# A change to a kernel

A Trainium2 kernel in Tile. Each change is traced through the code before it is run; then its result is given, and at the end why.

## The inputs

From the reference program:

~~~python
D_MODEL = 1024
BATCH = 1
SEQ = 512
DEPTH = 2
N_Q_HEADS = 8
N_KV_HEADS = 2
HEAD_DIM = 64
ATTN_WIDTH = N_Q_HEADS * HEAD_DIM
KV_WIDTH = N_KV_HEADS * HEAD_DIM
WINDOW = 128
ATTN_BLOCK = 128
GMLP_GROUPS = 4
GMLP_GROUP_DIM = 128
GMLP_WIDTH = GMLP_GROUPS * GMLP_GROUP_DIM
CHUNK = 128
SPLITS = (ATTN_WIDTH, KV_WIDTH, KV_WIDTH, ATTN_WIDTH,
          GMLP_WIDTH, GMLP_WIDTH, GMLP_WIDTH, D_MODEL, D_MODEL)
IN_WIDTH = sum(SPLITS)
ALPHA = (2 * DEPTH) ** 0.25
BETA = (8 * DEPTH) ** -0.25
LN_EPS = 1e-5
NSA_HEADS = 8
NSA_GROUPS = 2
NSA_HPG = NSA_HEADS // NSA_GROUPS
CMP_LEN = 32
CMP_STRIDE = 16
CMP_HIDDEN = 256
SEL_BLK = 64
N_SEL = 16
WINDOW_2 = 512
DSA_HEADS = 8
DSA_KV_RANK = 128
IDX_HEADS = 8
IDX_DIM = 64
DSA_TOPK = 256
DIFF_HEADS = 8
DIFF_DIM = 64
D_FF = 4 * D_MODEL
NUM_BUCKETS = 32
MAX_DISTANCE = 128
REL_HEADS = NSA_HEADS + DSA_HEADS
QBLK = 128
N_EVEN = (DEPTH + 1) // 2
N_ODD = DEPTH // 2
ALPHA_2 = (2 * DEPTH) ** 0.25
BETA_2 = (8 * DEPTH) ** -0.25
def setup_inputs(seed=0):
    out = dict(first_inputs(seed))
    for name, value in second_inputs(seed + 1).items():
        if name != "x":
            out[name + "_2"] = value
    return out
def setup_inputs(seed=0):
    import zlib
    import numpy as np
    out = dict(_drawn_inputs(seed))
    spreads = {}
    factors = {'b_in': 8.0,
     'attn_sinks': 8.0,
     'gmlp_ln_g': 8.0,
     'gmlp_ln_b': 8.0,
     'w_spatial': 2.811,
     'b_spatial': 8.0,
     'ada_b_2': 3.633,
     'nsa_pe_k_2': 8.0,
     'nsa_w1_k_2': 3.494,
     'nsa_w2_k_2': 3.588,
     'dsa_kv_norm_2': 8.0,
     'diff_subln_2': 8.0}
    for name, (base, spread) in spreads.items():
        noise = np.random.default_rng([zlib.crc32(name.encode()), seed]).standard_normal(out[name].shape)
        drawn = base * np.exp(spread * noise) if base else spread * noise
        out[name] = __import__('jax').numpy.asarray(drawn.astype(out[name].dtype))
    for name, factor in factors.items():
        out[name] = (out[name] * factor).astype(out[name].dtype)
    return out
~~~

## The kernel

This version passes the check below. Parts that the changes do not touch are left out, as marked.

~~~python
import math
from contextlib import ExitStack
from types import SimpleNamespace
import numpy as np
import concourse.bass as bass
from concourse import mybir
from concourse.masks import make_identity
F32 = mybir.dt.float32
F32R = mybir.dt.float32r
BF16 = mybir.dt.bfloat16
AF = mybir.ActivationFunctionType
ALU = mybir.AluOpType
AX = mybir.AxisListType
PSUM = bass.MemoryType.PSUM
DRAM = bass.MemoryType.DRAM
P = 128
S = 512
NT = S // P
D = 1024
KD = D // P
ALPHA = 4.0 ** 0.25
EPS = 1e-5
NEG = 1e30
def _c(a):
    return np.ascontiguousarray(a)
def fpack(w):
    k, c = w.shape
    return _c(w.reshape(k // P, P, c // P, P).transpose(2, 1, 0, 3).reshape(c // P, P, k))
def bpack(wa, wg):
    def one(w):
        return w.reshape(4, P, -1, P).transpose(2, 1, 0, 3).reshape(-1, P, 512)
    return _c(np.concatenate([one(wa), one(wg)], 2))
def tpack(w, n=512):
    k, c = w.shape
    return _c(w.reshape(k // 256, 2, P, c // n, n).transpose(3, 0, 2, 1, 4).reshape(-1, P, 2 * n))
def cols(v):
    v = v.reshape(-1, P)
    return _c(v.T)
# ... lines 39 to 48 left out
        gates = np.concatenate([np.arange(P) + P * c + b for c in range(8) for b in (2816, 3840)])
# ... lines 50 to 79 left out
    ik = w[:, 2456:2520]
# ... lines 81 to 103 left out
def bucket_table():
    n = np.arange(640) - 127
    nf = np.maximum(n, 1).astype(np.float32)
    large = 16 + (np.log(nf / np.float32(16)) / np.float32(math.log(8)) * np.float32(16)).astype(np.int32)
    b = np.where(n < 16, n, np.minimum(large, 31))
    t = np.zeros((33, 640), np.float32)
    t[:32] = (np.arange(32)[:, None] == b) & (n >= 0)
    t[32] = np.where(n < 0, NEG, 0.0)
    return t
class Ctx:
    def __init__(g, ctx, tc, A):
        nc = tc.nc
        g.tc, g.nc, g.A = tc, nc, A
        pool = lambda name, bufs, **k: ctx.enter_context(tc.tile_pool(name=name, bufs=bufs, **k))
        g.const = pool("const", 1)
        g.xp = pool("xp", 1)
        g.rawp = pool("raw", RAW)
        g.k8p = pool("k8", 12)
        g.t2p = pool("t2", 20)
        g.sm = pool("sm", 2)
        g.dr = pool("dr", 1, space=DRAM)
        g.psp = pool("ps", 8, space=PSUM)
        g.sides, g.pend = [], []
        g.plan, g.taken, g.raws, g.parts = [], 0, {}, {}
    def psum(g):
        return g.psp.tile([P, 512], F32, tag="ps", name="ps")
    def t2(g, shape=(P, 512), dtype=F32, name="t2"):
        return g.t2p.tile(list(shape), dtype, tag="t2", name=name)
    def k8(g, shape, dtype=F32, name="k8"):
        return g.k8p.tile(list(shape), dtype, tag="k8", name=name)
    def small(g, shape, name, bufs=2):
        return g.sm.tile([P] + list(shape), F32, tag=name, name=name, bufs=bufs)
    def _load(g, j):
        if j < len(g.plan) and j not in g.raws:
            ap, whole = g.plan[j]
            n = ap.shape[-1]
            r = g.rawp.tile([P, 1024], F32, tag="raw", name="raw")
            g.nc.sync.dma_start(r[:, :n], ap)
            g.raws[j] = (r, n, whole)
    def _split(g, j):
        if j < len(g.plan) and j not in g.parts:
            g._load(j)
            r, n, whole = g.raws[j]
            if whole:
                g.parts[j] = r
                return
            t = g.k8([P, 2, 1024], F32R, name="hl")
            g.nc.scalar.copy(t[:, 0, :n], r[:, :n])
            g.nc.vector.tensor_tensor(t[:, 1, :n], r[:, :n], t[:, 0, :n].bitcast(F32), op=ALU.subtract)
            g.parts[j] = t
    def take(g, ap, ahead=2):
        j = g.taken
        want = g.plan[j][0]
        assert (want.tensor.name, want.offset) == (ap.tensor.name, ap.offset), (j, want, ap)
        g.taken += 1
        for i in range(j, j + ahead + 1):
            g._split(i)
        for i in range(j, j + ahead + RAW):
            g._load(i)
        g.raws.pop(j)
        return g.parts.pop(j)
    def prefetch(g, n):
        g._split(g.taken + n)
    def spawn(g, gen, rate):
        s = [gen, rate, 0.0]
        g.sides.append(s)
        return s
    def tick(g, cost):
        for s in list(g.sides):
            s[2] = min(s[2] + cost * s[1], 4.0)
            while s[2] > 0:
                c = next(s[0], None)
                if c is None:
                    g.sides.remove(s)
                    break
                if c is BLOCKED:
                    s[2] = 0.0
                    break
                s[2] -= c
    def until(g, s, done):
        while s in g.sides and not done():
            if next(s[0], None) is None:
                g.sides.remove(s)
    def join(g, s, also=0.0):
        while s in g.sides:
            c = next(s[0], None)
            if c is None:
                g.sides.remove(s)
                break
            assert c is not BLOCKED
            if also:
                others = [o for o in g.sides if o is not s]
                keep, g.sides = g.sides, others
                g.tick(c * also)
                g.sides = [o for o in keep if o is s or o in g.sides]
RAW = 4
BLOCKED = "blocked"
MM = 0.216
class Later:
    def __init__(self):
        self.n, self.ev = 0, {}
    def at(self, delay, fn):
        self.ev.setdefault(self.n + delay, []).append((delay, fn))
    def step(self):
        c = 0.05
        todo = self.ev.pop(self.n, [])
        i = 0
        while i < len(todo):
            c += todo[i][1]() or 0.0
            todo += self.ev.pop(self.n, [])
            i += 1
        self.n += 1
        return c
    def run(self, units):
        for u in units:
            if u is BLOCKED:
                yield self.step() if self.ev else BLOCKED
                continue
            self.at(0, lambda: u(self))
            yield self.step()
        while self.ev:
            yield self.step()
def m3(g, out, ah, al, bh, bl, start, stop):
    mm = g.nc.tensor.matmul
    mm(out, ah, bh, start=start, stop=False)
    mm(out, ah, bl, start=False, stop=False)
    mm(out, al, bh, start=False, stop=stop)
def group(g, w, x, kc=KD, base=0, ps=None, cols=slice(0, S), xk=None):
    ps = g.psum() if ps is None else ps
    w4 = w[:, :, base:base + kc * P].rearrange("p a (k m) -> p a k m", k=kc)
    xk = xk or (lambda k: (x[:, 0, k], x[:, 1, k]))
    for k in range(kc):
        xh, xl = xk(k)
        m3(g, ps[:, cols], w4[:, 0, k], w4[:, 1, k], xh[:, cols], xl[:, cols], k == 0, k == kc - 1)
        if k % 2:
            g.tick(6 * MM * (cols.stop - cols.start) / S)
    return ps
def first_groups(g, aps, x, evacs):
    ws, pss = [], [g.psum() for _ in aps]
    for j, ap in enumerate(aps):
        ws.append(g.take(ap, 1))
        group(g, ws[j], x, ps=pss[j], cols=slice(0, 256))
        if g.pend:
            g.pend.pop(0)()
    while g.pend:
        g.pend.pop(0)()
    for j in range(len(aps)):
        group(g, ws[j], x, ps=pss[j], cols=slice(256, 512))
        evacs[j](pss[j])
def starting_groups(g, aps, x, evacs, feed):
    feed(0)
    ws, pss = [g.take(ap, 0) for ap in aps], [g.psum() for _ in aps]
    for k2 in range(KD // 2):
        if k2:
            feed(k2)
        for w, ps in zip(ws, pss):
            w4 = w.rearrange("p a (k m) -> p a k m", k=KD)
            for k in (2 * k2, 2 * k2 + 1):
                m3(g, ps, w4[:, 0, k], w4[:, 1, k], x[:, 0, k], x[:, 1, k], k == 0, k == KD - 1)
    for ps, ev in zip(pss, evacs):
        ev(ps)
def tout(g, w, lhs, evac, n=512, first=0, stride=None):
    nch = KD // 2
    stride = stride or nch
    for h in range(w.shape[0] // stride):
        acc = [g.psum()[:, :n] for _ in range(NT)]
        for c in range(nch):
            wt = g.take(w[h * stride + first + c])
            for t in range(NT):
                tstep(g, wt, lhs, acc[t], c, t, n)
        for t in range(NT):
            evac(t, h, acc[t])
def tstep(g, wt, lhs, acc, c, t, n=512):
    w4 = wt[:, :, :2 * n].rearrange("p a (k m) -> p a k m", k=2)
    for k in range(2):
        lh, ll = lhs(t, 2 * c + k)
        m3(g, acc, lh, ll, w4[:, 0, k], w4[:, 1, k], 2 * c + k == 0, 2 * c + k == KD - 1)
    g.tick(6 * MM * n / 512)
# ... lines 282 to 308 left out
def rstd_of(g, var, n=1, mult=None):
    nc = g.nc
    e = g.small([n], "e")
    if mult is None:
        nc.gpsimd.tensor_scalar(e, var, EPS, None, op0=ALU.add)
    else:
        nc.gpsimd.tensor_scalar(e, var, mult, EPS, op0=ALU.mult, op1=ALU.add)
    r = g.small([n], "rs")
    nc.gpsimd.tensor_tensor(r, e, g.mhalf.to_broadcast([P, n]), op=ALU.pow)
    return r
def row(g, dram):
    t = [g.t2(name="row") for _ in range(2)]
    for h in range(2):
        g.nc.sync.dma_start(t[h], dram[h * 512:(h + 1) * 512].partition_broadcast(P))
    return t
class Norm:
    def __init__(n, g, x, cols, grow, brow, out=None):
        n.g, n.x, n.cols, n.grow, n.brow, n.out = g, x, cols, grow, brow, out
        n.st, n.xn = {}, {}
        n.xT = None if out is not None else g.xp.tile([P, 2, KD, S], F32R, tag="xT", name="xT")
    def stats(n, t, h):
        if h == 0:
            n.st[t] = n.g.small([2, 6], "st", bufs=5)
        n.g.nc.vector.bn_stats(n.st[t][:, h], n.x[:, t, h * 512:(h + 1) * 512])
# ... lines 333 to 366 left out
    def residual(n):
        if n.out is not None:
            return
        g, nc = n.g, n.g.nc
        for t in range(NT):
            for h in range(2):
                s = slice(h * 512, (h + 1) * 512)
                nc.gpsimd.tensor_tensor(n.xn[t][h], n.xn[t][h], n.grow[h], op=ALU.mult)
                nc.gpsimd.tensor_tensor(n.x[:, t, s], n.xn[t][h], n.brow[h], op=ALU.add)
def ln_rows(g, gd, bd, add=None):
    nc = g.nc
    gr, br = row(g, gd), row(g, bd)
    for h in range(2):
        nc.gpsimd.tensor_scalar(gr[h], gr[h], ALPHA, None, op0=ALU.mult)
        nc.gpsimd.tensor_scalar(br[h], br[h], ALPHA, None, op0=ALU.mult)
    if add is not None:
        a = row(g, add)
        for h in range(2):
            nc.gpsimd.tensor_tensor(br[h], br[h], a[h], op=ALU.add)
    return gr, br
def ln_cols(g, dram):
    t = g.small([2, 8], "lncol")
    g.nc.sync.dma_start(t, dram)
    return t[:, 0], t[:, 1]
def mod_cols(g, gb, sh, sc):
    nc = g.nc
    t = g.small([2, 8], "modc")
    nc.vector.scalar_tensor_tensor(t[:, 0], sc, 1.0, gb[0], op0=ALU.add, op1=ALU.mult)
    nc.vector.scalar_tensor_tensor(t[:, 1], sc, 1.0, gb[1], op0=ALU.add, op1=ALU.mult)
    nc.vector.tensor_tensor(t[:, 1], t[:, 1], sh, op=ALU.add)
    return t[:, 0], t[:, 1]
def softmax(g, ps, w, bias, nm, sm, first=1e25, p=None):
    nc = g.nc
    p = g.t2(name="p")[:, :w] if p is None else p
    nc.vector.tensor_tensor_reduce(out=p, in0=ps, in1=bias, scale=1.0, scalar=first, op0=ALU.add, op1=ALU.min,
                                   accum_out=nm)
    nc.scalar.activation(p, p, AF.Exp, bias=nm, scale=-1.0, accum_out=sm)
    return p
def by_key(g, blocks, act):
    nc = g.nc
    tp = g.psum()
    for b, p in enumerate(blocks):
        nc.tensor.transpose(tp[:, b * P:(b + 1) * P], p, g.ident)
    w = len(blocks) * P
    pT = g.t2(name="pT")
    (nc.scalar.copy if act else nc.vector.tensor_copy)(pT[:, :w], tp[:, :w])
    return pT
def to_features(g, o, hi, lo, col=None):
    nc = g.nc
    ps = g.psum()
    for t in range(NT):
        nc.tensor.transpose(ps[:, t * P:(t + 1) * P], o[:, t], g.ident)
    if col is None:
        nc.scalar.copy(hi, ps)
        nc.vector.tensor_tensor(lo, ps, hi.bitcast(F32), op=ALU.subtract)
    else:
        nc.scalar.activation(hi, ps, AF.Copy, scale=col)
        nc.vector.scalar_tensor_tensor(lo, ps, col, hi.bitcast(F32), op0=ALU.mult, op1=ALU.subtract)
    return 4 * 0.06
def two_parts(g, hi, lo, src):
    g.nc.scalar.copy(hi, src)
    g.nc.vector.tensor_tensor(lo, src, hi.bitcast(F32), op=ALU.subtract)
LOOK = 3
def plan1(A, l):
    wf = A["b1_wf"][l]
    f = lambda *js: [(wf[j], False) for j in js]
    t = lambda w: [(w[j], False) for j in range(w.shape[0])]
    out = f(0, 1, 2, 4, 3, 5) + t(A["b1_wv"][l]) + f(*range(6, 18))
    for c in range(8):
        out += (f(18, 19, 20, 21) if c == 0 else f(18 + 2 * c, 19 + 2 * c) if c > 1 else []) + [(A["b1_wb"][l, c], False)]
    return out + t(A["b1_wo"][l])
def block1_layer(g, l, x, xT, rows, cols, feed=None, begin=None):
    nc, A = g.nc, g.A
    wf = A["b1_wf"][l]
    nf = wf.shape[0]
    bcol = g.small([nf], "bcol")
    nc.sync.dma_start(bcol, A["b1_bcol"][l])
    hcol = g.small([nf], "hcol")
    nc.gpsimd.tensor_scalar(hcol, bcol, 0.5, None, op0=ALU.mult)
    kT, vt = g.t2(name="kT"), g.t2(name="v")
    v = vt.rearrange("p (t c) -> p t c", t=NT)
    q = g.k8([P, 4, S], name="q")
    def ev_k(ps):
        nc.vector.tensor_scalar(kT, ps, bcol[:, 0:1], None, op0=ALU.add)
    def ev_q(c, j):
        return lambda ps: nc.vector.tensor_scalar(q[:, c], ps, bcol[:, j:j + 1], -0.125, op0=ALU.add, op1=ALU.mult)
# ... lines 453 to 459 left out
    sink = g.small([8], "sink")
    nc.sync.dma_start(sink, A["b1_sink"][l].partition_broadcast(P))
    nsink = g.small([8], "nsink")
    nc.gpsimd.tensor_scalar(nsink, sink, -1.0, None, op0=ALU.mult)
    w = g.take(wf[3]).rearrange("p a (k m) -> p a k m", k=KD)
    ps = g.psum()
    for t in range(NT):
        s = slice(t * P, (t + 1) * P)
        for k in range(KD):
            m3(g, ps[:, s], xT[:, 0, k, s], xT[:, 1, k, s], w[:, 0, k], w[:, 1, k], k == 0, k == KD - 1)
        g.tick(6 * MM)
    nc.vector.tensor_tensor(vt, ps, brow[1], op=ALU.add)
    ev_q(3, 5)(group(g, g.take(wf[5]), xT))
    vg = g.k8([P, NT, 512], name="vg")
    als = [alibi(g, 0), alibi(g, 1)]
    def ev_vg(t, h, ps):
        nc.vector.tensor_tensor(vg[:, t], ps, brow[0], op=ALU.add)
        nc.scalar.activation(vg[:, t], vg[:, t], AF.Gelu)
    tout(g, A["b1_wv"][l], by_token(xT), ev_vg)
    u = g.k8([P, 4, S], name="u")
    for c in range(4):
        ps = group(g, g.take(wf[6 + c]), xT)
        nc.scalar.activation(u[:, c], ps, AF.Gelu, bias=bcol[:, 6 + c:7 + c])
    y = {}
    attn = g.spawn(Later().run(attend1(g, q, kT, v, sink, nsink, y, als)), 0.45)
    def silu_group(dst, j):
        ps = group(g, g.take(wf[j]), xT)
        th = g.t2(name="th")
        nc.scalar.activation(th, ps, AF.Tanh, bias=hcol[:, j:j + 1], scale=0.5)
        nc.vector.tensor_scalar(dst, ps, bcol[:, j:j + 1], 0.5, op0=ALU.add, op1=ALU.mult)
        nc.vector.scalar_tensor_tensor(dst, th, 1.0, dst, op0=ALU.add, op1=ALU.mult)
    ws = g.t2((P, 4, P), name="ws")
    nc.sync.dma_start(ws, A["b1_ws"][l])
    nc.gpsimd.affine_select(out=ws, in_=ws, pattern=[[0, 4], [1, P]], compare_op=ALU.is_ge, fill=0.0,
                            base=0, channel_multiplier=-1)
    bs = g.t2((P, 4, P), name="bs")
    nc.sync.dma_start(bs.rearrange("p a b -> p (a b)"), A["b1_bs"][l].partition_broadcast(P))
    def vnorm():
        for t in range(NT):
            st = g.small([6], "vst")
            nc.vector.bn_stats(st, vg[:, t])
            mv = g.small([2], "mv")
            nc.vector.bn_aggr(mv, st)
            r = rstd_of(g, mv[:, 1:2])
            nc.vector.tensor_scalar(vg[:, t], vg[:, t], mv[:, 0:1], r, op0=ALU.subtract, op1=ALU.mult)
            nc.gpsimd.tensor_tensor(vg[:, t], vg[:, t], gln[0], op=ALU.mult)
            nc.gpsimd.tensor_tensor(vg[:, t], vg[:, t], gln[1], op=ALU.add)
            yield 1.0
    vn = g.spawn(vnorm(), 0.3)
# ... lines 509 to 513 left out
    def mix(c):
        nc.gpsimd.tensor_tensor(u[:, c], u[:, c], zg[:, c], op=ALU.mult)
        ps = g.psum()
        for t in range(NT):
            nc.tensor.matmul(ps[:, t * P:(t + 1) * P], vg[:, t, c * P:(c + 1) * P], ws[:, c], start=True, stop=True)
        m = zg[:, c].rearrange("p (t c) -> p t c", t=NT)
        nc.vector.tensor_tensor(m, ps.rearrange("p (t c) -> p t c", t=NT), bs[:, c:c + 1, :].to_broadcast([P, NT, P]), op=ALU.add)
        nc.vector.tensor_tensor(zg[:, c], zg[:, c], u[:, c], op=ALU.mult)
        two_parts(g, yg[c // 2][:, 0, c % 2], yg[c // 2][:, 1, c % 2], zg[:, c])
# ... lines 523 to 530 left out
    def attn_out(c):
        ps = g.psum()
        for t in range(NT):
            nc.tensor.transpose(ps[:, t * P:(t + 1) * P], y[c][:, t], g.ident)
        nc.vector.tensor_tensor(za[:, c], ps, za[:, c], op=ALU.mult)
        two_parts(g, ya[c // 2][:, 0, c % 2], ya[c // 2][:, 1, c % 2], za[:, c])
    def merge(c, th, w):
        if c % 2 == 0:
            mg.append(g.k8([P, 2, 2, S], F32R, name="mg"))
        for b, yy in enumerate((ya, yg)):
            ps = group(g, w, None, 4, 512 * b, xk=lambda k: (yy[k // 2][:, 0, k % 2], yy[k // 2][:, 1, k % 2]))
            nc.vector.scalar_tensor_tensor(th[b], th[b], 1.0, ps, op0=ALU.add, op1=ALU.mult)
        nc.gpsimd.tensor_tensor(th[0], th[0], th[1], op=ALU.add)
        hi, lo = mg[c // 2][:, 0, c % 2], mg[c // 2][:, 1, c % 2]
        nc.scalar.activation(hi, th[0], AF.Copy, scale=0.5)
        nc.vector.scalar_tensor_tensor(lo, th[0], 0.5, hi.bitcast(F32), op0=ALU.mult, op1=ALU.subtract)
    def gate(c, b):
        j = 18 + 2 * c + b
        ps = group(g, g.take(wf[j]), xT)
        s = g.t2(name="th")
        nc.scalar.activation(s, ps, AF.Tanh, bias=hcol[:, j:j + 1], scale=0.5)
        return s
# ... lines 553 to 566 left out
    def ev(t, h, ps):
        nc.vector.tensor_tensor(x[:, t, h * 512:(h + 1) * 512], x[:, t, h * 512:(h + 1) * 512], ps, op=ALU.add)
        norm.stats(t, h)
    tout_norm(g, A["b1_wo"][l], by_token4(mg), ev, norm)
    return norm.xT
def alibi(g, c):
    nc = g.nc
    al = g.t2((P, 2, 2 * P), name="al")
    for a in range(2):
        nc.sync.dma_start(al[:, a], g.A["c_alibi"])
        nc.gpsimd.tensor_scalar(al[:, a], al[:, a], 2.0 ** -(c + 4 * a + 1), None, op0=ALU.mult)
    return al
def attend1(g, q, kT, v, sink, nsink, y, als):
    nc = g.nc
    for c in range(4):
        if c < 2:
            als.append(alibi(g, c + 2))
        st = SimpleNamespace(nm=g.small([NT, 2], "nm"), sums=g.small([NT, 2], "sums"), pv=g.psum())
        for t in range(NT):
            yield lambda pl: unit1(g, pl, c, t, q, kT, v, sink, nsink, y, als[c], st)
def unit1(g, pl, c, t, q, kT, v, sink, nsink, y, al, st):
    nc = g.nc
    nb = 2 if t else 1
# ... lines 590 to 600 left out
    def s2():
        pT = by_key(g, [p[:, a, b * P:(b + 1) * P] for a in range(2) for b in range(nb)], t % 2)
        pl.at(1, lambda: s3(pT))
        return 2 * nb * 0.06
# ... lines 605 to 624 left out
def start(g):
    nc, A = g.nc, g.A
    g.ident = g.const.tile([P, P], F32, name="ident")
    make_identity(nc, g.ident)
    g.identb = g.const.tile([P, P], BF16, name="identb")
    nc.gpsimd.tensor_copy(g.identb, g.ident)
    g.mhalf = g.const.tile([P, 1], F32, name="mhalf")
    nc.gpsimd.memset(g.mhalf, -0.5)
    xT = g.xp.tile([P, 2, KD, S], F32R, tag="xT", name="xT")
# ... lines 634 to 639 left out
    def feed(k):
        k2 = slice(2 * k, 2 * k + 2)
        nc.scalar.copy(xT[:, 0, k2], raw[k])
        nc.vector.tensor_tensor(xT[:, 1, k2], raw[k], xT[:, 0, k2].bitcast(F32), op=ALU.subtract)
    return xT, feed
def residual0(g, x):
    nc, A = g.nc, g.A
    for t in range(NT):
        nc.sync.dma_start(x[:, t], A["x"][:, t])
    b = row(g, A["b1_rows"][0, 0])
    for t in range(NT):
        for h in range(2):
            s = slice(h * 512, (h + 1) * 512)
            nc.gpsimd.tensor_scalar(x[:, t, s], x[:, t, s], ALPHA, None, op0=ALU.mult)
            nc.gpsimd.tensor_tensor(x[:, t, s], x[:, t, s], b[h], op=ALU.add)
def ada_start(g):
    nc, A = g.nc, g.A
    c = g.const.tile([P, 8], F32, name="cact")
    nc.sync.dma_start(c, A["c_col"])
    th = g.const.tile([P, 8], F32, name="cth")
    nc.scalar.activation(th, c, AF.Tanh, scale=0.5)
    nc.vector.tensor_scalar(th, th, 1.0, 0.5, op0=ALU.add, op1=ALU.mult)
    nc.vector.tensor_tensor(c, c, th, op=ALU.mult)
    g.cact = c
    g.ones = g.const.tile([P, 1], F32, name="ones")
    nc.gpsimd.memset(g.ones, 1.0)
    g.adab = g.const.tile([P, 2, 48], F32, name="adab")
    nc.sync.dma_start(g.adab, A["ada_bcol"])
    g.adac = g.const.tile([P, 2, 4, 8], F32, name="adac")
    g.grow = {(l, i): g.dr.tile([1, D], F32, name=f"grow{l}{i}") for l in range(2) for i in range(2)}
def ada(g, l):
    nc, A = g.nc, g.A
    def load(n):
        j, k = divmod(n, KD)
        r = g.t2(name="adar")
        nc.sync.dma_start(r, A["ada_w"][l, k * P:(k + 1) * P, j * 512:(j + 1) * 512])
        return r
    rs = [load(0), load(1)]
    for j in range(12):
# ... lines 679 to 693 left out
        ps = g.psum()
# ... lines 695 to 704 left out
        yield 1.0
def modulations(g, done):
    yield from bias_vectors(g)
    yield from ada(g, 0)
    done.add(True)
    yield from ada(g, 1)
def bias_vectors(g):
    nc, A = g.nc, g.A
    w = g.const.tile([33, 16], F32, name="rb")
    nc.gpsimd.memset(w[32:33], 1.0)
    nc.sync.dma_start(w[0:32], A["rel_bias"])
    g.bvec = g.dr.tile([16, 640], F32, name="bvec")
# ... lines 717 to 730 left out
def bias_tile(g, h):
    t = g.t2(name="bt")
    src = bass.AP(tensor=g.bvec.tensor, offset=g.bvec.offset + h * 640, ap=[[1, P], [1, 512]])
    g.nc.sync.dma_start(t, src)
    return t
def bias_cols(t, first, n, step=1):
    c = t[:, 511 - first:512 - first]
    return bass.AP(tensor=c.tensor, offset=c.offset, ap=[list(c.ap[0]), [-step, n]])
def plan_even(A):
    f = lambda *js: [(A["ev_wf"][j], False) for j in js]
    t = lambda w, whole=False: [(w[j], whole) for j in range(w.shape[0])]
    return (f(0, 1, 2, 3) + t(A["ev_wt"]) + t(A["nsa_w1k"], True) + t(A["nsa_w1v"], True) + f(4, 5, 6, 10, 7, 11, 8, 12, 9, 13, 14, 15, 16)
            + t(A["ev_wo"]))
def by_token4(parts):
    return lambda t, k: tuple(parts[k // 2][:, i, k % 2, t * P:(t + 1) * P] for i in range(2))
def by_token(xT):
    return lambda t, k: (xT[:, 0, k, t * P:(t + 1) * P], xT[:, 1, k, t * P:(t + 1) * P])
def even_mixer(g, xT):
    nc, A = g.nc, g.A
    wf = A["ev_wf"]
    vv = g.k8([P, 4, 512], name="vv")
    ks, kw = vv[:, 0], vv[:, 1]
    vs, vw = vv[:, 2].rearrange("p (t c) -> p t c", t=NT), vv[:, 3].rearrange("p (t c) -> p t c", t=NT)
    blocks = {}
    def ev_c(s):
        def ev(ps):
            blocks[s] = blocks_of(g, ps, s)
        return ev
# ... lines 759 to 761 left out
    gates = g.small([NT, 8, 3], "gates", 1)
    iw = g.small([NT, 8], "iw", 1)
    ss = g.small([NT], "ss")
    def ev(t, h, ps):
        nc.vector.tensor_copy(vs[:, t], ps[:, 0:128])
        nc.scalar.copy(vw[:, t], ps[:, 128:256])
        nc.vector.tensor_copy(ckv[:, t], ps[:, 256:384])
        junk = g.t2(name="junk")
        nc.scalar.activation(junk[:, :P], ps[:, 256:384], AF.Square, accum_out=ss[:, t:t + 1])
        nc.scalar.activation(gates[:, t].rearrange("p h b -> p (h b)"), ps[:, 384:408], AF.Tanh, scale=0.5)
        nc.vector.tensor_scalar(iw[:, t], ps[:, 408:416], 8 ** -0.5 * 64 ** -0.5, None, op0=ALU.mult)
    tout(g, A["ev_wt"], by_token(xT), ev, n=416)
    nc.vector.tensor_scalar(gates, gates, 1.0, 0.5, op0=ALU.add, op1=ALU.mult)
    rs = rstd_of(g, ss, NT, 1.0 / 128)
    kvn = g.t2((P, P), name="kvn")
    nc.sync.dma_start(kvn, A["kv_norm"].partition_broadcast(P))
    for t in range(NT):
        nc.vector.scalar_tensor_tensor(ckv[:, t], ckv[:, t], rs[:, t:t + 1], kvn, op0=ALU.mult, op1=ALU.mult)
    kc, vc = g.small([32], "kc", 1), g.small([P], "vc", 1)
    w2k, w2v = g.t2((P, 2, P), name="w2k"), g.t2((P, 2, 64), name="w2v")
    nc.sync.dma_start(w2k, A["nsa_w2k"])
    nc.sync.dma_start(w2v, A["nsa_w2v"])
    hk = compress(g, blocks["k"], "k")
    hv = compress(g, blocks["v"], "v")
    q = {}
    def q_group(c, j):
        q[c] = g.t2(name="q")
        nc.scalar.mul(q[c], group(g, g.take(wf[j]), xT), -0.125)
    q_group(0, 4)
    ps = g.psum()
    for b in range(2):
        nc.tensor.matmul(ps[:, 0:62], w2k[:, b], hk[:, b], start=b == 0, stop=b == 1)
    nc.vector.tensor_copy(kc[0:64, 0:31], ps[0:64, 0:31])
    nc.scalar.copy(kc[64:128, 0:31], ps[64:128, 31:62])
    ps = g.psum()
    for a in range(2):
        for b in range(2):
            nc.tensor.matmul(ps[0:31, a * 64:a * 64 + 64], hv[:, b, a * 31:a * 31 + 31], w2v[:, b], start=b == 0, stop=b == 1)
    nc.vector.tensor_copy(vc[0:31], ps[0:31, 0:128])
    oT = []
    nsa = g.spawn(Later().run(nsa_units(g, q, ks, kw, vs, vw, kc, vc, gates, oT)), 0.7)
    ik = g.t2(name="ik")
    nc.scalar.copy(ik, group(g, g.take(wf[5]), xT))
    isc = {t: g.t2(name="isc") for t in range(1, NT)}
    idx = [(c, a, t) for c in range(4) for a in range(2) for t in range(1, NT)]
    pend = []
    def idx_unit(iq, c, a, t):
        w = (t + 1) * P
        r = slice(64 * a, 64 * a + 64)
        ps = g.psum()
        nc.tensor.matmul(ps[:, :w], iq[r, t * P:(t + 1) * P], ik[r, :w], start=True, stop=True)
        rel = g.t2(name="rel")
        nc.scalar.activation(rel[:, :w], ps[:, :w], AF.Relu)
        h = 2 * c + a
        if h == 0:
            nc.vector.tensor_scalar(isc[t][:, :w], rel[:, :w], iw[:, t, 0:1], None, op0=ALU.mult)
        else:
            nc.vector.scalar_tensor_tensor(isc[t][:, :w], rel[:, :w], iw[:, t, h:h + 1], isc[t][:, :w],
                                           op0=ALU.mult, op1=ALU.add)
        g.tick(w * 4 / 2400)
    for c in range(4):
        iq = g.t2(name="iq")
        nc.vector.tensor_copy(iq, group(g, g.take(wf[6 + c]), xT))
        for a in range(2):
            for t in range(1, NT):
                idx_unit(iq, c, a, t)
        if c < 3:
            q_group(c + 1, 10 + c)
    for t in range(1, NT):
        nc.gpsimd.affine_select(out=isc[t][:, t * P:(t + 1) * P], in_=isc[t][:, t * P:(t + 1) * P], pattern=[[-1, P]],
                                compare_op=ALU.is_ge, fill=-1e30, base=0, channel_multiplier=1)
    masks = {}
    topk = g.spawn(top_k(g, isc, masks), 1.0)
    wuk, wuv = g.t2(name="wuk"), g.t2(name="wuv")
    nc.sync.dma_start(wuk, A["dsa_wuk"])
    nc.sync.dma_start(wuv, A["dsa_wuv"])
    dq = {}
    def dq_group(c):
        dq[c] = g.t2(name="dq")
        nc.scalar.mul(dq[c], group(g, g.take(wf[13 + c]), xT), -0.125)
    ckT = g.t2(name="ckT")
    ps = g.psum()
    for t in range(NT):
        nc.tensor.transpose(ps[:, t * P:(t + 1) * P], ckv[:, t], g.ident)
    nc.vector.tensor_copy(ckT, ps)
    dq_group(0)
    dk = g.k8([P, 4, S], name="dk")
    for c in range(4):
        ps = g.psum()
        nc.tensor.matmul(ps, wuk[:, c * P:(c + 1) * P], ckT, start=True, stop=True)
        nc.scalar.copy(dk[:, c], ps)
        g.tick(0.85)
    dv = g.k8([P, NT, 512], name="dv")
    for t in range(NT):
        ps = g.psum()
        nc.tensor.matmul(ps, ckT[:, t * P:(t + 1) * P], wuv, start=True, stop=True)
        nc.vector.tensor_copy(dv[:, t], ps)
        g.tick(0.85)
    for c in range(1, 4):
        dq_group(c)
    g.join(nsa, also=1.0)
    g.join(topk)
    dsa = g.spawn(Later().run(dsa_units(g, dq, dk, dv, masks, oT)), 1.0)
    g.join(dsa)
    return oT
def blocks_of(g, ps, s):
    nc = g.nc
    qt = g.k8([P, 2, 16, 64], name="qt")[:, 0]
    for par in range(2):
        for a in range(2):
            src = ps[a * 64:a * 64 + 64, par:par + 1]
            src = bass.AP(tensor=src.tensor, offset=src.offset, ap=[list(src.ap[0]), [2, 16], [16, 31]])
            dst = qt[par * 64:par * 64 + 64, :, a * 31:a * 31 + 31]
            if par:
                nc.scalar.copy(dst, src)
            else:
                nc.vector.tensor_copy(dst, src)
    pe = g.small([16], "pe")
    nc.sync.dma_start(pe, g.A["nsa_pe" + s])
    nc.vector.tensor_copy(qt[:, :, 62], pe)
    return qt
def compress(g, qt, s):
    nc, A = g.nc, g.A
    hid = [g.psum(), g.psum()]
    for c in range(4):
        w1 = g.take(A["nsa_w1" + s][c]).rearrange("p (a b) -> p a b", a=4)
        for j in range(4):
            for b in range(2):
                nc.tensor.matmul(hid[b][:, :63], w1[:, j, b * P:(b + 1) * P], qt[:, 4 * c + j, :63],
                                 start=c + j == 0, stop=c == 3 and j == 3)
    out = g.small([2, 62], "cmp" + s, 1)
    pb = g.small([2], "peb")
    for b in range(2):
        nc.vector.tensor_copy(pb[:, b:b + 1], hid[b][:, 62:63])
        nc.scalar.activation(out[:, b], hid[b][:, :62], AF.Gelu_apprx_tanh, bias=pb[:, b:b + 1])
    return out
def top_k(g, isc, masks):
    nc = g.nc
    for t in range(1, NT):
        w = (t + 1) * P
        acc = isc[t]
        for _ in range(16):
            m8 = g.small([8], "m8")
            nc.vector.max(m8, acc[:, :w])
            nc.vector.match_replace(out=acc[:, :w], in_to_replace=m8, in_values=acc[:, :w], imm_value=-3e38)
            yield 1.2
        masks[t] = g.t2((P, 512), BF16, name="tm")
        nc.vector.tensor_scalar(masks[t][:, :w], acc[:, :w], -2e38, 2.0 ** 100, op0=ALU.is_gt, op1=ALU.mult)
        yield 0.3
def new_part(g, oT):
    oT.append(g.k8([P, 2, 2, S], F32R, name="oT"))
def nsa_units(g, q, ks, kw, vs, vw, kc, vc, gates, oT):
    nc = g.nc
    bts = [[bias_tile(g, 0), bias_tile(g, 4)]]
    for c in range(4):
        while c not in q:
            yield BLOCKED
        if c < 3:
            bts.append([bias_tile(g, c + 1), bias_tile(g, c + 5)])
        if c % 2 == 0:
            new_part(g, oT)
        st = SimpleNamespace(sums=g.small([3, NT, 2], "sums6"), nm=g.small([3, NT, 2], "nm6"), o=g.t2((P, NT, P), name="o"),
                             bt=bts[c], q=q[c], part=(oT[c // 2][:, 0, c % 2], oT[c // 2][:, 1, c % 2]))
        st.gates = gates.rearrange("p t (a c) b -> p b t a c", a=2)[:, :, :, :, c]
        for b in range(3):
            st.pv = pv = g.psum()
            for a in range(2):
                if b == 0:
                    yield lambda pl: cmp_unit(g, pl, st, pv, a, kc, vc)
                else:
                    for t in range(NT):
                        yield lambda pl: nsa_unit(g, pl, st, pv, a, b, t, *((ks, vs) if b == 1 else (kw, vw)))
def nsa_branch(g, pl, st, pv, b):
    nc = g.nc
    s = st.sums[:, b]
    nc.vector.tensor_scalar(s, s, 1e-30, None, op0=ALU.max)
    nc.vector.reciprocal(s, s)
    nc.vector.tensor_tensor(s, s, st.gates[:, b], op=ALU.mult)
    o = st.o if b == 0 else g.t2((P, NT, P), name="ob")
    nc.vector.tensor_tensor(o.rearrange("p t (a d) -> p t a d", a=2), pv.rearrange("p (t a d) -> p t a d", t=NT, a=2),
                            s.unsqueeze(3).to_broadcast([P, NT, 2, 64]), op=ALU.mult)
    if b:
        (nc.gpsimd if b == 1 else nc.vector).tensor_tensor(st.o, st.o, o, op=ALU.add)
    if b == 2:
        pl.at(2, lambda: to_features(g, st.o, *st.part))
def cmp_unit(g, pl, st, pv, a, kc, vc):
    nc = g.nc
    r = slice(64 * a, 64 * a + 64)
    ps = g.psum()
# ... lines 951 to 958 left out
    def s2():
        tp = g.psum()
        pT = g.t2(name="pT")
        for t in range(NT):
            n = 8 * t + 7
            nc.tensor.transpose(tp[:n, t * P:(t + 1) * P], p[:, t, :n], g.ident)
        for t in range(NT):
            n = 8 * t + 7
            nc.vector.tensor_copy(pT[:n, t * P:(t + 1) * P], tp[:n, t * P:(t + 1) * P])
        pl.at(1, lambda: s3(pT))
        return 4 * 0.06
    def s3(pT):
        for t in range(NT):
            n = 8 * t + 7
            nc.tensor.matmul(pv[:, (2 * t + a) * 64:(2 * t + a + 1) * 64], pT[:n, t * P:(t + 1) * P],
                             vc[:n, a * 64:a * 64 + 64], start=True, stop=True)
        if a == 1:
            nsa_branch(g, pl, st, pv, 0)
        return 4 * 0.11
    pl.at(LOOK, s2)
    return 4 * 0.1
def nsa_unit(g, pl, st, pv, a, b, t, k, v):
    nc = g.nc
    r = slice(64 * a, 64 * a + 64)
    w = (t + 1) * P
    ps = g.psum()
    nc.tensor.matmul(ps[:, :w], st.q[r, t * P:(t + 1) * P], k[r, :w], start=True, stop=True)
    p = softmax(g, ps[:, :w], w, bias_cols(st.bt[a], 512 - w, w), st.nm[:, b, t, a:a + 1], st.sums[:, b, t, a:a + 1])
    def s2():
        pT = by_key(g, [p[:, n * P:(n + 1) * P] for n in range(t + 1)], b == 1)
        pl.at(1, lambda: s3(pT))
        return (t + 1) * 0.06
    def s3(pT):
        for n in range(t + 1):
            nc.tensor.matmul(pv[:, (2 * t + a) * 64:(2 * t + a + 1) * 64], pT[:, n * P:(n + 1) * P],
                             v[:, n, a * 64:a * 64 + 64], start=n == 0, stop=n == t)
        if a == 1 and t == NT - 1:
            nsa_branch(g, pl, st, pv, b)
        return (t + 1) * 0.11
    pl.at(LOOK, s2)
    return w * 4 / 2400
def dsa_units(g, q, k, v, masks, oT):
    nc = g.nc
    bts = [[bias_tile(g, 8), bias_tile(g, 9)]]
    for c in range(4):
        if c < 3:
            bts.append([bias_tile(g, 8 + 2 * (c + 1) + a) for a in range(2)])
        if c % 2 == 0:
            new_part(g, oT)
        st = SimpleNamespace(sums=g.small([NT, 2], "sums"), nm=g.small([NT, 2], "nm"), pv=g.psum(), bt=bts[c], q=q[c],
                             k=k[:, c], part=(oT[2 + c // 2][:, 0, c % 2], oT[2 + c // 2][:, 1, c % 2]))
        for a in range(2):
            for t in range(NT):
                yield lambda pl: dsa_unit(g, pl, st, c, a, t, v, masks)
def dsa_unit(g, pl, st, c, a, t, v, masks):
    nc = g.nc
    r = slice(64 * a, 64 * a + 64)
    w = (t + 1) * P
    h = 2 * c + a
    ps = g.psum()
    nc.tensor.matmul(ps[:, :w], st.q[r, t * P:(t + 1) * P], st.k[r, :w], start=True, stop=t == 0)
    if t:
        nc.tensor.matmul(ps[:, :w], g.identb, masks[t][:, :w], start=False, stop=True)
    p = softmax(g, ps[:, :w], w, bias_cols(st.bt[a], 512 - w, w), st.nm[:, t, a:a + 1], st.sums[:, t, a:a + 1])
    def s2():
        pT = by_key(g, [p[:, n * P:(n + 1) * P] for n in range(t + 1)], t % 2)
        pl.at(1, lambda: s3(pT))
        return (t + 1) * 0.06
    def s3(pT):
# ... lines 1028 to 1042 left out
LAMBDA_INIT = 0.8 - 0.6 * math.exp(-0.3 * 1)
def plan_odd(A):
    f = lambda *js: [(A["od_wf"][j], False) for j in js]
    t = lambda w: [(w[j], False) for j in range(w.shape[0])]
    return f(0, 1, 2, 3) + t(A["od_wv"]) + f(*range(4, 16)) + t(A["od_wo"])
def odd_mixer(g, xT):
    nc, A = g.nc, g.A
    wf = A["od_wf"]
# ... lines 1051 to 1057 left out
    nlam = g.small([1], "nlam", 1)
    nc.vector.tensor_tensor(nlam, ls[:, 1:2], ls[:, 0:1], op=ALU.subtract)
    nc.vector.tensor_scalar(nlam, nlam, -LAMBDA_INIT, None, op0=ALU.add)
    sub = g.small([1], "sub", 1)
    nc.sync.dma_start(sub, A["diff_subln"])
    nc.vector.tensor_scalar(sub, sub, 1.0 - LAMBDA_INIT, None, op0=ALU.mult)
    q, k = {}, {}
    def ev_q(h):
        def ev(ps):
            q[h] = g.t2(name="q")
            nc.scalar.mul(q[h], ps, -0.125)
        return ev
    def ev_k(h):
        def ev(ps):
            k[h] = g.t2(name="k")
            nc.vector.tensor_copy(k[h], ps)
        return ev
    first_groups(g, [wf[j] for j in range(4)], xT, [ev_q(0), ev_k(0), ev_q(1), ev_k(1)])
    v = [g.k8([P, NT, 512], name="v") for _ in range(2)]
    def ev(t, h, ps):
        (nc.scalar.copy if t % 2 else nc.vector.tensor_copy)(v[h][:, t], ps)
    tout(g, A["od_wv"], by_token(xT), ev)
    oT = []
    diff = g.spawn(Later().run(diff_units(g, q, k, v, nlam, sub, oT)), 0.85)
    for j in range(4, 16):
        (ev_k if j % 2 else ev_q)(j // 2)(group(g, g.take(wf[j]), xT))
    g.join(diff)
    return oT
def diff_units(g, q, k, v, nlam, sub, oT):
    bts = [[bias_tile(g, 0), bias_tile(g, 1)]]
    for h in range(8):
        while h not in k:
            yield BLOCKED
        if h < 7:
            bts.append([bias_tile(g, 2 * h + 2 + m) for m in range(2)])
        if h % 2 == 0:
            new_part(g, oT)
        st = SimpleNamespace(sums=g.small([NT, 2], "sums"), nm=g.small([NT, 2], "nm"), ss=g.small([NT], "ss"), pv=g.psum(),
                             bt=bts[h], q=q[h], k=k[h], part=(oT[h // 2][:, 0, h % 2], oT[h // 2][:, 1, h % 2]))
        for t in range(NT):
            yield lambda pl: diff_unit(g, pl, st, h, t, v[h // 4], nlam, sub)
def diff_unit(g, pl, st, h, t, v, nlam, sub):
    nc = g.nc
    w = (t + 1) * P
    p = []
    for m in range(2):
        r = slice(64 * m, 64 * m + 64)
        ps = g.psum()
        nc.tensor.matmul(ps[:, :w], st.q[r, t * P:(t + 1) * P], st.k[r, :w], start=True, stop=True)
        p.append(softmax(g, ps[:, :w], w, bias_cols(st.bt[m], 512 - w, w), st.nm[:, t, m:m + 1], st.sums[:, t, m:m + 1]))
    def s1():
        s = st.sums[:, t]
        nc.vector.reciprocal(s, s)
        nc.vector.tensor_tensor(s[:, 1:2], s[:, 1:2], nlam, op=ALU.mult)
        nc.scalar.activation(p[1], p[1], AF.Copy, scale=s[:, 1:2])
        nc.vector.scalar_tensor_tensor(p[0], p[0], s[:, 0:1], p[1], op0=ALU.mult, op1=ALU.add)
    def s2():
        pT = by_key(g, [p[0][:, n * P:(n + 1) * P] for n in range(t + 1)], True)
        pl.at(1, lambda: s3(pT))
        return (t + 1) * 0.06
# ... lines 1118 to 1131 left out
    return 2 * w * 4 / 2400
def mixer_out(g, wname, oT, x, l, cols, rows):
    nc = g.nc
    g1 = row(g, g.grow[l, 0][0])
    norm = Norm(g, x, cols, *rows)
    def ev(t, h, ps):
        s = slice(h * 512, (h + 1) * 512)
        tmp = g.t2(name="tmp")
        nc.vector.tensor_tensor(tmp, ps, g1[h], op=ALU.mult)
        nc.vector.tensor_tensor(x[:, t, s], x[:, t, s], tmp, op=ALU.add)
        norm.stats(t, h)
    tout_norm(g, g.A[wname], by_token4(oT), ev, norm)
    return norm.xT
def plan_mlp(A, l):
    out = []
    for qr in range(4):
        out += [(A["mlp_w1"][l, 8 * qr + f], False) for f in range(8)]
        out += [(A["mlp_w2"][l, 16 * h + 4 * qr + c], False) for h in range(2) for c in range(4)]
    return out
def mlp(g, l, x, xT, cols, rows, out=None):
# ... lines 1152 to 1154 left out
    for qr in range(4):
        hid = []
        def ev_h(f):
            def ev(ps):
                if f % 2 == 0:
                    hid.append(g.k8([P, 2, 2, S], F32R, name="hid"))
                r = g.t2(name="r")
                nc.scalar.activation(r, ps, AF.Relu)
                nc.vector.tensor_tensor(r, r, r, op=ALU.mult)
                two_parts(g, hid[f // 2][:, 0, f % 2], hid[f // 2][:, 1, f % 2], r)
            return ev
# ... lines 1166 to 1172 left out
        def ev(t, h, ps):
            s = slice(h * 512, (h + 1) * 512)
            tmp = g.t2(name="tmp")
            nc.vector.tensor_tensor(tmp, ps, g2[h], op=ALU.mult)
            (nc.vector if norm else nc.gpsimd).tensor_tensor(x[:, t, s], x[:, t, s], tmp, op=ALU.add)
            if norm:
                norm.stats(t, h)
        if norm:
            tout_norm(g, w2, by_token4(hid), ev, norm, first=qr * 4, stride=16)
        else:
            tout(g, w2, by_token4(hid), ev, first=qr * 4, stride=16)
    return norm.xT
def program(tc, A, out):
    with ExitStack() as ctx:
        g = Ctx(ctx, tc, A)
        ctx.enter_context(tc.manual_schedule())
        g.plan = plan1(A, 0) + plan1(A, 1) + plan_even(A) + plan_mlp(A, 0) + plan_odd(A) + plan_mlp(A, 1)
        xT, feed = start(g)
        x = g.xp.tile([P, NT, D], F32, tag="x", name="x")
        done, mod = set(), []
        def begin():
            residual0(g, x)
            ada_start(g)
            mod.append(g.spawn(modulations(g, done), 0.4))
        def cols0():
            return ln_cols(g, A["b1_lncol"][0])
        def rows0():
            return ln_rows(g, A["b1_rows"][0, 1], A["b1_rows"][0, 2], A["b1_rows"][1, 0])
        xT = block1_layer(g, 0, x, xT, rows0, cols0, feed, begin)
        def cols1():
            g.until(mod[0], lambda: done)
            return mod_cols(g, ln_cols(g, A["b1_lncol"][1]), g.adac[:, 0, 0], g.adac[:, 0, 1])
        xT = block1_layer(g, 1, x, xT, lambda: ln_rows(g, A["b1_rows"][1, 1], A["b1_rows"][1, 2]), cols1)
        b2 = A["b2_rows"]
        for l in range(2):
            oT = (even_mixer if l == 0 else odd_mixer)(g, xT)
            cols = mod_cols(g, ln_cols(g, A["b2_lncol"][l, 0]), g.adac[:, l, 2], g.adac[:, l, 3])
            xT = mixer_out(g, "ev_wo" if l == 0 else "od_wo", oT, x, l, cols, ln_rows(g, b2[l, 0, 0], b2[l, 0, 1]))
            if l == 0:
                def cols3():
                    g.join(mod[0])
                    return mod_cols(g, ln_cols(g, A["b2_lncol"][0, 1]), g.adac[:, 1, 0], g.adac[:, 1, 1])
                xT = mlp(g, l, x, xT, cols3, lambda: ln_rows(g, b2[l, 1, 0], b2[l, 1, 1]))
            else:
                mlp(g, l, x, xT, lambda: None, lambda: (row(g, b2[l, 1, 0]), row(g, b2[l, 1, 1])), out=out)
def kernel(**inputs):
    import concourse.bacc as bacc
    import concourse.tile as tile
    from concourse.bass_utils import run_bass_kernel_spmd
    arrays = layout({n: np.asarray(a) for n, a in inputs.items()})
    nc = bacc.Bacc("TRN2", target_bir_lowering=False, num_devices=1)
    A = {n: nc.dram_tensor(f"in_{n}", a.shape, F32, kind="ExternalInput").ap() for n, a in arrays.items()}
    out = nc.dram_tensor("out", (S, D), F32, kind="ExternalOutput").ap()
    with tile.TileContext(nc) as tc:
        program(tc, A, out)
    r = run_bass_kernel_spmd(nc, [{f"in_{n}": a for n, a in arrays.items()}], core_ids=[0])
    return np.asarray(r.results[0]["out"]).reshape(1, S, D)
~~~

## The check

Each version is built for the chip and then run in the instruction-level simulator with its race detector on. The run must end, and the outputs must be finite and agree with the reference within bounds. A version can fail by a data race, a semaphore race, a deadlock, NaN or inf, wrong values, a read of memory that it has not written, or a refusal by the build. The simulator fills memory that was never written with NaN and refuses most reads of bytes that still belong to an earlier tile. Tile gives a tile its slot at its first write; tiles of one tag take their slots in the order in which the code first writes them, while other ready work may be reordered; a deadlock over slots is found when the kernel is built.

## Change 1, to the kernel above

~~~diff
--- before.py
+++ after.py
@@ -427,6 +427,7 @@
     g.nc.scalar.copy(hi, src)
     g.nc.vector.tensor_tensor(lo, src, hi.bitcast(F32), op=ALU.subtract)
 LOOK = 3
+R_ATTN, R_NSA, R_IDX, R_TOPK, R_DIFF, R_MOD = 0.45, 0.3, 0.6, 1.0, 0.85, 0.4
 def plan1(A, l):
     wf = A["b1_wf"][l]
     f = lambda *js: [(wf[j], False) for j in js]
@@ -481,7 +482,7 @@
         ps = group(g, g.take(wf[6 + c]), xT)
         nc.scalar.activation(u[:, c], ps, AF.Gelu, bias=bcol[:, 6 + c:7 + c])
     y = {}
-    attn = g.spawn(Later().run(attend1(g, q, kT, v, sink, nsink, y, als)), 0.45)
+    attn = g.spawn(Later().run(attend1(g, q, kT, v, sink, nsink, y, als)), R_ATTN)
     def silu_group(dst, j):
         ps = group(g, g.take(wf[j]), xT)
         th = g.t2(name="th")
@@ -783,10 +784,9 @@
     nc.sync.dma_start(w2v, A["nsa_w2v"])
     hk = compress(g, blocks["k"], "k")
     hv = compress(g, blocks["v"], "v")
-    q = {}
+    q, iq, dq = Parts(g, "q"), Parts(g, "iq"), Parts(g, "dq")
     def q_group(c, j):
-        q[c] = g.t2(name="q")
-        nc.scalar.mul(q[c], group(g, g.take(wf[j]), xT), -0.125)
+        nc.scalar.mul(q.new(c), group(g, g.take(wf[j]), xT), -0.125)
     q_group(0, 4)
     ps = g.psum()
     for b in range(2):
@@ -798,47 +798,24 @@
         for b in range(2):
             nc.tensor.matmul(ps[0:31, a * 64:a * 64 + 64], hv[:, b, a * 31:a * 31 + 31], w2v[:, b], start=b == 0, stop=b == 1)
     nc.vector.tensor_copy(vc[0:31], ps[0:31, 0:128])
-    oT = []
-    nsa = g.spawn(Later().run(nsa_units(g, q, ks, kw, vs, vw, kc, vc, gates, oT)), 0.7)
+    oT = {}
+    nsa = g.spawn(Later().run(nsa_units(g, q, ks, kw, vs, vw, kc, vc, gates, oT)), R_NSA)
     ik = g.t2(name="ik")
     nc.scalar.copy(ik, group(g, g.take(wf[5]), xT))
     isc = {t: g.t2(name="isc") for t in range(1, NT)}
-    idx = [(c, a, t) for c in range(4) for a in range(2) for t in range(1, NT)]
-    pend = []
-    def idx_unit(iq, c, a, t):
-        w = (t + 1) * P
-        r = slice(64 * a, 64 * a + 64)
-        ps = g.psum()
-        nc.tensor.matmul(ps[:, :w], iq[r, t * P:(t + 1) * P], ik[r, :w], start=True, stop=True)
-        rel = g.t2(name="rel")
-        nc.scalar.activation(rel[:, :w], ps[:, :w], AF.Relu)
-        h = 2 * c + a
-        if h == 0:
-            nc.vector.tensor_scalar(isc[t][:, :w], rel[:, :w], iw[:, t, 0:1], None, op0=ALU.mult)
-        else:
-            nc.vector.scalar_tensor_tensor(isc[t][:, :w], rel[:, :w], iw[:, t, h:h + 1], isc[t][:, :w],
-                                           op0=ALU.mult, op1=ALU.add)
-        g.tick(w * 4 / 2400)
+    idx = g.spawn(Later().run(idx_units(g, iq, ik, iw, isc)), R_IDX)
     for c in range(4):
-        iq = g.t2(name="iq")
-        nc.vector.tensor_copy(iq, group(g, g.take(wf[6 + c]), xT))
-        for a in range(2):
-            for t in range(1, NT):
-                idx_unit(iq, c, a, t)
+        nc.vector.tensor_copy(iq.new(c), group(g, g.take(wf[6 + c]), xT))
         if c < 3:
             q_group(c + 1, 10 + c)
-    for t in range(1, NT):
-        nc.gpsimd.affine_select(out=isc[t][:, t * P:(t + 1) * P], in_=isc[t][:, t * P:(t + 1) * P], pattern=[[-1, P]],
-                                compare_op=ALU.is_ge, fill=-1e30, base=0, channel_multiplier=1)
+    g.join(idx, also=1.0)
     masks = {}
-    topk = g.spawn(top_k(g, isc, masks), 1.0)
+    topk = g.spawn(top_k(g, isc, masks), R_TOPK)
     wuk, wuv = g.t2(name="wuk"), g.t2(name="wuv")
     nc.sync.dma_start(wuk, A["dsa_wuk"])
     nc.sync.dma_start(wuv, A["dsa_wuv"])
-    dq = {}
     def dq_group(c):
-        dq[c] = g.t2(name="dq")
-        nc.scalar.mul(dq[c], group(g, g.take(wf[13 + c]), xT), -0.125)
+        nc.scalar.mul(dq.new(c), group(g, g.take(wf[13 + c]), xT), -0.125)
     ckT = g.t2(name="ckT")
     ps = g.psum()
     for t in range(NT):
@@ -859,11 +836,49 @@
         g.tick(0.85)
     for c in range(1, 4):
         dq_group(c)
+    g.join(topk, also=1.0)
+    dsa = g.spawn(Later().run(dsa_units(g, dq, dk, dv, masks, oT)), 1.0)
     g.join(nsa, also=1.0)
-    g.join(topk)
-    dsa = g.spawn(Later().run(dsa_units(g, dq, dk, dv, masks, oT)), 1.0)
     g.join(dsa)
-    return oT
+    return [oT[k] for k in sorted(oT)]
+class Parts:
+    def __init__(n, g, name):
+        n.g, n.name, n.made = g, name, []
+    def new(n, c):
+        if not n.made:
+            n.tile = n.g.k8([P, 4, S], name=n.name)
+        n.made.append(c)
+        return n.tile[:, c]
+    def __contains__(n, c):
+        return c in n.made
+    def __getitem__(n, c):
+        return n.tile[:, c]
+def idx_units(g, iq, ik, iw, isc):
+    for c in range(4):
+        while c not in iq:
+            yield BLOCKED
+        for a in range(2):
+            for t in range(1, NT):
+                yield lambda pl: idx_unit(g, pl, iq[c], 2 * c + a, t, ik, iw, isc[t])
+def idx_unit(g, pl, iq, h, t, ik, iw, isc):
+    nc = g.nc
+    w = (t + 1) * P
+    r = slice(64 * (h % 2), 64 * (h % 2) + 64)
+    ps = g.psum()
+    nc.tensor.matmul(ps[:, :w], iq[r, t * P:(t + 1) * P], ik[r, :w], start=True, stop=True)
+    def s1():
+        rel = g.t2(name="rel")
+        nc.scalar.activation(rel[:, :w], ps[:, :w], AF.Relu)
+        if h == 0:
+            nc.vector.tensor_scalar(isc[:, :w], rel[:, :w], iw[:, t, 0:1], None, op0=ALU.mult)
+        else:
+            nc.vector.scalar_tensor_tensor(isc[:, :w], rel[:, :w], iw[:, t, h:h + 1], isc[:, :w], op0=ALU.mult, op1=ALU.add)
+        if h == 7:
+            s = isc[:, t * P:w]
+            nc.gpsimd.affine_select(out=s, in_=s, pattern=[[-1, P]], compare_op=ALU.is_ge, fill=-1e30, base=0,
+                                    channel_multiplier=1)
+    pl.at(0, s1)
+    return w * 4 / 2400
 def blocks_of(g, ps, s):
     nc = g.nc
     qt = g.k8([P, 2, 16, 64], name="qt")[:, 0]
@@ -908,8 +923,8 @@
         masks[t] = g.t2((P, 512), BF16, name="tm")
         nc.vector.tensor_scalar(masks[t][:, :w], acc[:, :w], -2e38, 2.0 ** 100, op0=ALU.is_gt, op1=ALU.mult)
         yield 0.3
-def new_part(g, oT):
-    oT.append(g.k8([P, 2, 2, S], F32R, name="oT"))
+def new_part(g, oT, i):
+    oT[i] = g.k8([P, 2, 2, S], F32R, name="oT")
 def nsa_units(g, q, ks, kw, vs, vw, kc, vc, gates, oT):
     nc = g.nc
     bts = [[bias_tile(g, 0), bias_tile(g, 4)]]
@@ -919,7 +934,7 @@
         if c < 3:
             bts.append([bias_tile(g, c + 1), bias_tile(g, c + 5)])
         if c % 2 == 0:
-            new_part(g, oT)
+            new_part(g, oT, c // 2)
         st = SimpleNamespace(sums=g.small([3, NT, 2], "sums6"), nm=g.small([3, NT, 2], "nm6"), o=g.t2((P, NT, P), name="o"),
                              bt=bts[c], q=q[c], part=(oT[c // 2][:, 0, c % 2], oT[c // 2][:, 1, c % 2]))
         st.gates = gates.rearrange("p t (a c) b -> p b t a c", a=2)[:, :, :, :, c]
@@ -1004,7 +1019,7 @@
         if c < 3:
             bts.append([bias_tile(g, 8 + 2 * (c + 1) + a) for a in range(2)])
         if c % 2 == 0:
-            new_part(g, oT)
+            new_part(g, oT, 2 + c // 2)
         st = SimpleNamespace(sums=g.small([NT, 2], "sums"), nm=g.small([NT, 2], "nm"), pv=g.psum(), bt=bts[c], q=q[c],
                              k=k[:, c], part=(oT[2 + c // 2][:, 0, c % 2], oT[2 + c // 2][:, 1, c % 2]))
         for a in range(2):
@@ -1077,12 +1092,12 @@
     def ev(t, h, ps):
         (nc.scalar.copy if t % 2 else nc.vector.tensor_copy)(v[h][:, t], ps)
     tout(g, A["od_wv"], by_token(xT), ev)
-    oT = []
-    diff = g.spawn(Later().run(diff_units(g, q, k, v, nlam, sub, oT)), 0.85)
+    oT = {}
+    diff = g.spawn(Later().run(diff_units(g, q, k, v, nlam, sub, oT)), R_DIFF)
     for j in range(4, 16):
         (ev_k if j % 2 else ev_q)(j // 2)(group(g, g.take(wf[j]), xT))
     g.join(diff)
-    return oT
+    return [oT[k] for k in sorted(oT)]
 def diff_units(g, q, k, v, nlam, sub, oT):
     bts = [[bias_tile(g, 0), bias_tile(g, 1)]]
     for h in range(8):
@@ -1091,7 +1106,7 @@
         if h < 7:
             bts.append([bias_tile(g, 2 * h + 2 + m) for m in range(2)])
         if h % 2 == 0:
-            new_part(g, oT)
+            new_part(g, oT, h // 2)
         st = SimpleNamespace(sums=g.small([NT, 2], "sums"), nm=g.small([NT, 2], "nm"), ss=g.small([NT], "ss"), pv=g.psum(),
                              bt=bts[h], q=q[h], k=k[h], part=(oT[h // 2][:, 0, h % 2], oT[h // 2][:, 1, h % 2]))
         for t in range(NT):
@@ -1193,7 +1208,7 @@
         def begin():
             residual0(g, x)
             ada_start(g)
-            mod.append(g.spawn(modulations(g, done), 0.4))
+            mod.append(g.spawn(modulations(g, done), R_MOD))
         def cols0():
             return ln_cols(g, A["b1_lncol"][0])
         def rows0():
~~~

### Trace

1. Hunks in order.
- Constants: the NSA rate falls from 0.7 to `R_NSA` = 0.3; `R_IDX` = 0.6 is new; the other rates keep their values.
- `attn` spawn: same 0.45.
- `q`, `iq`, `dq` become `Parts`: one k8 tile `[P, 4, S]` each, in place of t2 tiles.
- `oT` becomes a dict; the index units move to a side generator; `g.join(idx, also=1.0)` is added; the `affine_select` moves into `idx_unit` at `h == 7`.
- `dq_group` writes `dq.new(c)`.
- Joins: `join(topk)`, spawn `dsa`, `join(nsa, also=1.0)`, `join(dsa)`. NSA and DSA units now interleave, touching tags t2 (20 slots), ps (8), k8 (12).
- `new_part` takes an index; the three callers pass `c // 2`, `2 + c // 2`, `h // 2`.
- `odd_mixer` and `R_MOD`: bookkeeping only.

2. Can a side read a part before its write is traced? In `nc.scalar.mul(q.new(c), group(g, g.take(wf[j]), xT), -0.125)` Python evaluates `q.new(c)` first, and it runs `n.made.append(c)`. Then `group` runs, and it calls `g.tick(6 * MM ...)` at k = 1, 3, 5, 7, with cost 1.296 each. The `mul` is traced only after `group` returns. During those four ticks `c in q` is already true. The same holds for `nc.vector.tensor_copy(iq.new(c), group(...))`.

3. Does the base have the same window? It has `q[c] = g.t2(name="q")` before `group`, so the flag was set early there too. The base is safe only if NSA never reaches its `while c not in q` test inside that window. One NSA c holds 18 units, with cost about 2×(0.4+0.24+0.44) for compression and 2×2×(2.13+0.6+1.1) = 15.3 for the other two branches, about 18 in all. At rate 0.7 the three groups before `q_group(1, 10)` ends, plus the index ticks, give roughly 0.7×(15.5+3.8) = 13.5, below 18. NSA is therefore still in c = 0. At rate 0.3 it is slower still, so `q` stays safe by budget: through the whole c loop it earns 0.3×8×5.18 = 12.4, under 18.

4. The same question for `iq`, first trip. `idx` is spawned, then `iq.new(0)` runs: `n.tile = n.g.k8([P, 4, S])` and `made = [0]`. `g.take(wf[6])` follows, then `group`. At k = 1, `tick` sets the idx budget `s[2] = min(0 + 1.296×0.6, 4.0)` = 0.78 > 0 and calls `next(s[0])`. This is the generator's first step. `while c not in iq` finds 0 in `made` and does not yield `BLOCKED`. The unit a = 0, t = 1 is yielded, `self.at(0, ...)` queues it, and `self.step()` runs it.

5. That unit traces `nc.tensor.matmul(ps[:, :256], iq[0:64, 128:256], ik[0:64, :256], start=True, stop=True)` with `iq = n.tile[:, 0]`. No instruction has written this tile yet, since the `tensor_copy` comes after k = 7. `ik` is written by the `nc.scalar.copy` before the spawn, so only the stationary operand is at fault.
- The unit costs 0.05 + 256×4/2400 = 0.48, leaving 0.30.
- t = 2 costs 0.69, leaving −0.39.
- At k = 3 the budget is 0.39, and t = 3 runs at cost 0.90, leaving −0.51.
- At k = 5 it is 0.26, and a = 1, t = 1 runs, leaving −0.21.
- At k = 7 it is 0.57, and a = 1, t = 2 runs.

Five matmuls read `iq[:, 0]` before its first write in trace order. This follows from Python evaluation order alone, so it holds on every schedule.

6. Middle and last trips. The last unit of c = 0 runs during `q_group(1, 10)`, and idx then blocks on `1 not in iq`, which resets its budget to 0. `iq.new(1)` opens the same window, and the units for h = 2, 3 read `tile[:, 1]` ahead of its copy. For c = 3 the window is the group on `wf[9]`, with the same outcome. In these trips the tile holds a slot from the write of column 0, but column c is unwritten under the name `iq` in its own window.

7. What does the early read become? Dependencies follow trace order, so the matmul is a read with no earlier writer, and the later `tensor_copy` is ordered behind it as a write after a read. No race arises from that pair. Tile gives a slot at the first write, so at c = 0 the read names a tile with no slot yet. The Trainium skill does not say how the builder treats that; a refusal at build is possible. If the build goes through, the bytes read lie in a k8 slot that earlier `hl` tiles have cycled through, and the simulator refuses most reads of bytes that belong to an earlier tile. If it did not refuse, garbage would go through `rel` into `isc` and the top-k masks.

8. Is `dq` exposed? `dsa` is spawned after `dq_group(3)` has returned, so all four `mul` writes precede any read of `dq[c]`. It also follows `g.join(topk, also=1.0)`, which fills `masks[1..3]`.

9. Can `assert c is not BLOCKED` fire? `join(idx)` runs with `made = [0, 1, 2, 3]`, and `join(nsa)` runs after `q_group(3, 12)`, so neither generator blocks.

10. The moved `affine_select`. `pl.at(0, s1)` is picked up in the same `step` by `todo += self.ev.pop(self.n, [])`. At h = 7 it follows the last accumulate into `isc[:, :w]`, on `isc[:, t*P:w]`, which is SBUF and legal for GpSimd. `top_k` is spawned only after the join, so it reads masked scores.

11. `oT` order. The keys are 0, 1 from NSA and 2, 3 from DSA, and `sorted` restores the order that `by_token4` expects. In the odd mixer the keys 0 to 3 match the former list positions.

12. Slots.
- k8 late in the even mixer holds `vv`, `q`, `dq`, `dk`, `dv`, four `oT` and up to three prefetched `hl`, which is 12 of 12. `iq` is released by then. The allocation of `ckv` sits in lines left out.
- PSUM: interleaved NSA and DSA hold about two `pv` tiles each at a boundary, plus short-lived `ps` and `tp`, within 8.
- t2: up to eight bias tiles, three masks, `o`, and about four `p` per stream come near 20.

A slot deadlock at build is possible from k8 or t2, but the printed lines do not prove one.

13. Weighing. The read of `iq` before its write (steps 4 to 6) is certain. A slot deadlock (step 12) or a builder refusal of the slotless read (step 7) would be met earlier, but each is only possible. The forecast is a refused read of unwritten or stale memory at the first `idx_unit` matmul.

Verdict before the run: it reads memory that it has not written, or goes out of bounds (chance of passing: 4 in 100).

### Result

The version read memory that it had not written, or went out of bounds.

~~~text
RuntimeError: Attempt to read data for sbuf tensor iq_6716 (id: 860) accessed memory that's potentially conflicting with
  - hl_6277 (line 133, 
~~~

## Trying a fix

Steps 2, 4 and 5 found it: `iq.new(c)` marks the column made before `group` ticks, so the matmul reads `iq_6716` (id 860) over the bytes of `hl_6277`, created at line 133; there the message is cut. `q` and `dq` share the argument order; all three must run `group` first.

~~~diff
--- before.py
+++ after.py
@@ -787,5 +787,6 @@
     q, iq, dq = Parts(g, "q"), Parts(g, "iq"), Parts(g, "dq")
     def q_group(c, j):
-        nc.scalar.mul(q.new(c), group(g, g.take(wf[j]), xT), -0.125)
+        ps = group(g, g.take(wf[j]), xT)
+        nc.scalar.mul(q.new(c), ps, -0.125)
     q_group(0, 4)
     ps = g.psum()
@@ -806,5 +807,6 @@
     idx = g.spawn(Later().run(idx_units(g, iq, ik, iw, isc)), R_IDX)
     for c in range(4):
-        nc.vector.tensor_copy(iq.new(c), group(g, g.take(wf[6 + c]), xT))
+        ps = group(g, g.take(wf[6 + c]), xT)
+        nc.vector.tensor_copy(iq.new(c), ps)
         if c < 3:
             q_group(c + 1, 10 + c)
@@ -816,5 +818,6 @@
     nc.sync.dma_start(wuv, A["dsa_wuv"])
     def dq_group(c):
-        nc.scalar.mul(dq.new(c), group(g, g.take(wf[13 + c]), xT), -0.125)
+        ps = group(g, g.take(wf[13 + c]), xT)
+        nc.scalar.mul(dq.new(c), ps, -0.125)
     ckT = g.t2(name="ckT")
     ps = g.psum()
~~~

No tick falls between `new` and the write of its column, so `idx_units` stays blocked until the copy is traced. The risk is a slot deadlock: with NSA and DSA interleaved, t2 may hold eight bias tiles, three masks, one or two `o` and about eight `p` and `pT`, some 20 to 22 for 20 slots. Older `p` tiles need only transposes to be released, and k8 counts about 11 of 12, so a pass is likelier. Chance of passing: 73 in 100.

The patched version passed the check.

The pass confirms the reordering and that no slot deadlock follows; the patched version was not run on a chip. The patch cures the fault and gives up only the invalid early reads: rates, joins and `Parts` stay. "all three must run `group` first" is too strong: only `iq` was read early, since step 3's budget covers `q` and step 8 clears `dq`. The `q` and `dq` hunks were not tested alone. `ev_q` and `ev_k` in `odd_mixer` run after `group`, so they need no change.

## Why change 1 failed

The rule that decides the case comes from the check: most reads of bytes that still belong to an earlier tile are refused, this matmul's among them. Here `iq` and `hl` share the tag k8.

In the original kernel the index units ran inline after the copy. Its early `q[c] = g.t2(name="q")` was protected only by the NSA budget.

By the code, a chip would multiply stale bytes into `isc` and the top-k masks (not run).

The trace in hindsight. Steps 2, 4 and 5 decided it, by the right cause.

Two numbers are slightly off. Step 12 counts up to three prefetched `hl`; `take` with `ahead=2` pops its own part and leaves two, so the listed tiles sum to 11 of 12, as the try counted. Step 5 says "At k = 7 it is 0.57"; the recount is −0.214 + 0.778 = 0.56. The count of five early matmuls stands.

The result settles step 7's doubt: the build accepted the read before the first write, and the simulator refused it. It settles step 12 too: the run reached the simulator, so the build found no slot deadlock.

To carry over. When a side generator waits on a readiness flag, check that no `g.tick` between the setting of the flag and the traced write, including one inside a later argument of the same statement, can bring the generator to the read.
